# A change to a kernel

A Trainium2 kernel in raw Bass. Each change is traced through the code before it is run; then its result is given, and at the end why.

## The inputs

From the reference program:

~~~python
D_MODEL = 2048
BATCH = 1
SEQ = 256
DEPTH = 1
DEC_BATCH = 8
DEC_SEQ = 8
PAST_LEN = 256
PAGE_SIZE = 128
N_HEADS = 16
HEAD_DIM = D_MODEL // N_HEADS
KV_HEADS = 4
Q_PER_KV = N_HEADS // KV_HEADS
IDX_HEADS = 16
IDX_DIM = 64
TOPK_MAX = 256
Q_BLOCK = 64
N_BUCKETS = 32
MAX_DISTANCE = 128
HG_EXPAND = 128
HG_HEADS = D_MODEL // HG_EXPAND
HG_DK = HG_EXPAND
HG_DV = D_MODEL // HG_HEADS
HG_CHUNK = 32
MEM_LEN = 256
X_HEADS = 4
X_HEAD_DIM = D_MODEL // X_HEADS
D_FF = 11 * D_MODEL // 4
CONV_W = 3
EPS = 1e-6
A_WIDTH = N_HEADS * HEAD_DIM
KV_WIDTH = KV_HEADS * HEAD_DIM
B_WIDTH = HG_HEADS * HG_DV
HG_KWIDTH = HG_HEADS * HG_DK
MERGE_WIDTH = A_WIDTH
MIX_SIZES = (A_WIDTH, KV_WIDTH, KV_WIDTH, IDX_HEADS * IDX_DIM, IDX_HEADS, IDX_DIM,
             HG_KWIDTH, HG_KWIDTH, B_WIDTH, B_WIDTH, MERGE_WIDTH, MERGE_WIDTH)
MIX_WIDTH = sum(MIX_SIZES)
kernel_name = 'hybrid_dsa_hgrn2_memxattn_convffn_step'
~~~

The reference program's inputs, by name, type and shape:

~~~text
x_prompt: float32 [1, 256, 2048]
x_sample: float32 [8, 8, 2048]
mem_prompt: float32 [1, 256, 2048]
cache_k: float32 [1, 20, 128, 4, 128]
cache_v: float32 [1, 20, 128, 4, 128]
cache_idx_k: float32 [1, 20, 128, 64]
cache_mem_k: float32 [1, 8, 256, 4, 512]
cache_mem_v: float32 [1, 8, 256, 4, 512]
state_hgrn: float32 [1, 8, 16, 128, 128]
state_conv: float32 [1, 8, 2, 5632]
page_table: int32 [8, 2]
rel_bias: float32 [32, 16]
hg_lb: float32 [2, 2048]
g_pre_mix: float32 [1, 2048]
w_in: float32 [1, 2048, 16464]
hg_norm: float32 [1, 2048]
w_out: float32 [1, 2048, 2048]
g_post_mix: float32 [1, 2048]
g_pre_x: float32 [1, 2048]
g_mem: float32 [1, 2048]
w_xq: float32 [1, 2048, 2048]
w_xk: float32 [1, 2048, 2048]
w_xv: float32 [1, 2048, 2048]
w_xo: float32 [1, 2048, 2048]
g_post_x: float32 [1, 2048]
g_pre_ffn: float32 [1, 2048]
w_up: float32 [1, 2048, 11264]
conv_w: float32 [1, 3, 5632]
conv_b: float32 [1, 5632]
w_down: float32 [1, 5632, 2048]
g_post_ffn: float32 [1, 2048]
~~~

## The kernel

This version passes the check below. Parts that the changes do not touch are left out, as marked.

~~~python
import math
from contextlib import ExitStack
import numpy as np
import concourse.bass as bass
from concourse import mybir
FP32 = mybir.dt.float32
FP32R = mybir.dt.float32r
I32 = mybir.dt.int32
ALU = mybir.AluOpType
ACT = mybir.ActivationFunctionType
AX = mybir.AxisListType
P = 128
D = 2048
KD = D // P
SEQ = 256
DB, DT = 8, 8
NS = DB * DT
T = SEQ + NS
MEM = 256
PAGE = 128
NPG = 2
PAST = PAGE * NPG
POOL = 20
KVH, QPK, H = 4, 4, 16
IDX = 64
L_S = PAST + DT
TOPK_P, TOPK_S = 64, 66
PAD_S = -TOPK_S % 8
NB, NHG = 32, 16
XH, XD = 4, 4
FF = 5632
FT = FF // P
LV = 7
LVS = 3
R = 4
DOWN_K = FT // R
ARENA = 53184 - R * KD * P - KD * T
EPS = 1e-6
NEG = -1e30
O_Q, O_K, O_V, O_IQ, O_IW, O_IK = 0, 2048, 2560, 3072, 4096, 4112
O_HQ, O_HF, O_HI, O_HG, O_GA, O_GB = 4176, 6224, 8272, 10320, 12368, 14416
DIST0 = PAST + DT - 1
NDIST = 392
PAR_ROWS = (P, 120, 88)
PAR_DMAS = 14
BIAS_DMAS = 1 + 2 * H
HEAD_STEPS = 41
def parameter_rows(A):
    vec = [(0, 16 * i, A[n]) for i, n in enumerate(("g_pre_mix", "hg_norm", "g_post_mix", "g_pre_x", "g_mem",
                                                    "g_post_x", "g_pre_ffn", "g_post_ffn"))]
    vec += [(1, 0, A["hg_lb"][0:1]), (1, 16, A["hg_lb"][1:2]), (1, 32, A["conv_b"]), (1, 76, A["conv_w"][0, 0:1]),
            (2, 0, A["conv_w"][0, 1:2]), (2, 44, A["conv_w"][0, 2:3])]
    return [(g, r, v.rearrange("o (k p) -> (o k) p", p=P)) for g, r, v in vec]
CONST = {}
# ... lines 55 to 58 left out
    CONST[_name] = (_at, _cols)
    _at += _cols
NCONST = _at
def shape_constants():
    c = np.zeros((P, NCONST), np.float32)
    def put(name, a):
        o, n = CONST[name]
        a = np.asarray(a, np.float32).reshape(a.shape[0], n)
        c[:a.shape[0], o:o + n] = a
# ... lines 68 to 100 left out
    def __init__(self, eng, sem):
        self.eng, self.sem, self.base, self.n = eng, sem, 0, 0
    def did(self, ins):
        ins.then_inc(self.sem, 1)
        self.n += 1
    def sync(self):
        self.eng.wait_ge(self.sem, self.base + self.n)
    def then(self, ins):
        self.did(ins)
        self.sync()
    def enter(self, it, per):
        self.start, self.per = self.base + self.n, per
        self.base, self.n = self.start + it * per, 0
    def leave(self, count):
        assert self.n == self.per, (self.n, self.per)
        self.base, self.n = self.start + count * self.per, 0
def hybrid_layer(nc, A, O, const_dram):
    ctx = ExitStack()
    with ctx:
        def sem(name):
            return ctx.enter_context(nc.semaphore(name))
        ds = bass.ds
        ring_at = -(-nc.sbuf_base // 64) * 64
        ring = ctx.enter_context(nc.sbuf_tensor("ring", [P, R, KD, P], FP32))[:]
        h_at = ring_at + 4 * R * KD * P
        hT = ctx.enter_context(nc.sbuf_tensor("h", [P, KD, T], FP32))[:]
        arena_at = h_at + 4 * KD * T
        arena = ctx.enter_context(nc.sbuf_tensor("arena", [P, ARENA], FP32))
        pages = ctx.enter_context(nc.sbuf_tensor("pages", [1, DB * NPG], I32))
        psum = ctx.enter_context(nc.psum_tensor("psum", [P, 8 * 512], FP32))
        bias_dram = nc.dram_tensor("bias_by_distance", (H, P, NDIST), FP32, kind="Internal").ap()
        top = [0]
        def take(*shape):
            n = int(np.prod(shape))
            a = arena[:, top[0]:top[0] + n]
            top[0] += n
            assert top[0] <= ARENA
            if len(shape) == 2:
                a = a.rearrange("p (a b) -> p a b", a=shape[0])
            elif len(shape) == 3:
                a = a.rearrange("p (a b c) -> p a b c", a=shape[0], b=shape[1])
            return a
        def alias(name, offset, *shape):
            return nc.alloc_sbuf_tensor_at(name, [P] + list(shape), FP32R, offset=offset)[:]
        h_lo = alias("h_low", h_at, KD, T)
        w_lo = alias("w_low", ring_at, R, KD, P)
        SPLIT_AT = ARENA - KD * T - 2 * KD * P
        x_hi = alias("x_high", arena_at + 4 * SPLIT_AT, KD, T)
        w_hi = alias("w_high", arena_at + 4 * (SPLIT_AT + KD * T), 2, KD, P)
        def bank(i, n=1):
            return psum[:, 512 * i:512 * (i + n)]
        consts = take(NCONST)
        def const(name, rows=P):
            o, n = CONST[name]
            return consts[0:rows, o:o + n]
        ident, ones = const("ident"), const("ones")
# ... lines 157 to 169 left out
        BASE = top[0]
        G_PRE_MIX, G_HG, G_POST_MIX, G_PRE_X, G_MEM, G_POST_X, G_PRE_FFN, G_POST_FFN = \
# ... lines 172 to 174 left out
        MIX = top[0]
# ... lines 176 to 184 left out
        top[0] = C0
# ... lines 186 to 202 left out
        top[0] = C0
        x_rows = take(3, D)
        TA = top[0]
        top[0] = C0 - 1024 - 4096
        top[0] = C0 + 1024
# ... lines 208 to 220 left out
        top[0] = C0 - 4096
# ... lines 222 to 224 left out
        top[0] = TA
# ... lines 226 to 229 left out
        top[0] = MIX
# ... lines 231 to 233 left out
        vh = take(3, P)
# ... lines 235 to 239 left out
        qb = take(T)
        ke = take(T)
        keN = take(3, P)
        s1 = take(P)
        s2 = take(P)
        v_m = take(DB, P)
        s_new = take(DB, P)
        gate = take(3, T)
        hgr = take(T)
        osq = take(T)
        o_n = take(T)
        o_r = take(T)
        pcol = take(3)
        assert top[0] <= SPLIT_AT
        top[0] = CONST["causal"][0]
        s_old = take(2, DB, P)
        f_e = take(T)
        xs_hi, xs_lo = [alias(name, arena_at + 4 * (top[0] + P * i), P) for i, name in enumerate(("xs_high", "xs_low"))]
        assert top[0] + 2 * P <= CONST["scan_keep"][0]
        top[0] = BASE
        qx = take(KD, T)
        top[0] = MIX + KD * T
        kx = take(2, 2, D)
        assert top[0] <= SPLIT_AT
        top[0] = CONST["level"][0]
        kxT = take(2, XD, P)
        top[0] = MIX
        sxT = take(2, 4 * MEM // 4)
        px = take(2, MEM)
        pxT = take(2, MEM)
        pp = take(2, XH, MEM)
# ... lines 271 to 273 left out
        top[0] = BASE
        yT = take(FT, T)
        top[0] = BASE + 3 * D
        conv_rows = take(FF)
        assert top[0] <= BASE + FT * T
        top[0] = CONST["level"][0]
        conv_old = take(FT, 16)
        top[0] = BASE + FT * T
# ... lines 282 to 290 left out
        top[0] = BASE
        y_rows = take(3, D)
        S = {n: sem(n) for n in """
            x_loaded mem_loaded const_loaded par_loaded pages_loaded wik_loaded ikpage_loaded rel_loaded
            slab_used bank_free act_step dve_step pool_step small_set
            sumsq_done var_ready seed_ready diag_ready par_T par_evac lb_max lb_exp
            row_T x_evac h_evac m_evac
            ik_mm ik_evac idx_zero iw_T iw_evac idx_mm idx_free page_T page_evac dup_ready iqs_ready
            sidx_mm sidx_relu sidx_sum selected out_T out_evac out_sent memo_sent
            bias_mm bias_evac bias_stored bias_loaded
            q_staged v_staged bm_ready s_mm s_read s_max s_exp s_prob p_T p_evac pv_mm o_evac
            kv_loaded0 kv_loaded1 kt_T kt_evac b_staged
            f_ready logf_ready d_ready e_ready qk_ready a_mm aT_ready ke_T keN_ready s1_mm s1_ready st_mm
            vm_ready o_mm osq_ready ss_mm v_ready r_seed st_ready state_sent head_done pcol_ready
            sold_loaded0 sold_loaded1
            n_sum n_mm n_var n_seed n_t n_x n_sq n_h slab_hi slab_lo in_hi in_lo h_low xs_ready
            kx_loaded0 kx_loaded1 kx_T kx_edve kx_eact kx_used sx_evac sx_T sx_max sx_exp sx_prob sx_pT sx_pevac
            px_max px_exp px_prob px_T px_evac vx_mm vx_evac
            conv_loaded conv_T conv_evac ctx_ready c_ready g_ready y_done cn_T cn_evac xo_T xo_edve xo_eact final_sent
            """.split()}
        N = type("Semaphores", (), S)
        slab_ready = [sem(f"slab{j}_ready") for j in range(R)]
        kv_loaded = [N.kv_loaded0, N.kv_loaded1]
        sold_loaded = [N.sold_loaded0, N.sold_loaded1]
        kx_loaded = [N.kx_loaded0, N.kx_loaded1]
        w_in = A["w_in"][0].rearrange("(k p) n -> p k n", p=P)
        B_IQ, B_K, B_V, B_QQ, B_MEM = 0, 8, 12, 16, 32
        B_HG = 64
        B_OUT = B_HG + 6 * NHG
        B_XQ, B_XO = B_OUT + KD, B_OUT + 2 * KD
        B_UP = B_XO + KD
        B_DOWN = B_UP + 2 * FT
        B_END = B_DOWN + R * KD
        IN_HG, IN_OUT = 0, 4
        IN_XQ = IN_OUT + 4
        IN_XO = IN_XQ + KD
        IN_UP = IN_XO + 4
        FREE = 2
        ATT_S = float(P) ** -0.5
        X_S = float(512) ** -0.5
        TOK = [(0, P), (P, P), (SEQ, NS)]
# ... lines 332 to 347 left out
        def two_back(it, per, g):
            return it * per + max(g - 1, 0)
        block = ctx.enter_context(nc.Block())
        @block.sync
        def _(sp):
# ... lines 353 to 355 left out
            def slab(s, j, src):
                sp.wait_ge(N.slab_used, s - (R - 1))
                sp.dma_start(ring[:, j], src).then_inc(slab_ready[j], 16)
            def stretch(s0, tiles, w, col):
                with sp.Fori(0, tiles // R) as it:
                    for j in range(R):
                        slab(it * R + s0 + j, j, w[:, :, ds(it * (R * P) + col + j * P, P)])
# ... lines 363 to 372 left out
            with sp.Fori(0, NHG // 2) as it:
                for e in range(2):
                    for g, col in enumerate((O_HF, O_HQ, O_HI, O_HG, O_GA, O_GB)):
                        n = 6 * e + g
                        slab(it * 12 + B_HG + n, n % R, w_in[:, :, ds(it * (2 * P) + col + e * P, P)])
                        if g == 4:
                            sp.wait_ge(N.head_done, two_back(it, 2, e))
                            sp.dma_start(s_old[:, e], hg_in[ds(it * 2 + e, 1)].rearrange("o c b v -> (o c) b v"))\
                              .then_inc(sold_loaded[e], 16)
            stretch(B_OUT, 16, A["w_out"][0].rearrange("(k p) n -> p k n", p=P), 0)
            sp.wait_ge(N.head_done, NHG)
            sp.wait_ge(N.state_sent, 32 * NHG)
            for n in range(2):
# ... lines 386 to 415 left out
            with sp.Fori(0, KD) as it:
                for j in range(R):
                    sp.wait_ge(N.slab_used, it * R + B_DOWN + j - (R - 1))
                    sp.dma_start(ring[:, j, 0:DOWN_K], w_down[:, j * DOWN_K:(j + 1) * DOWN_K, ds(it * P, P)])\
                      .then_inc(slab_ready[j], 16)
# ... lines 421 to 430 left out
        def _(pe):
            mm, tr = nc.tensor.matmul, nc.tensor.transpose
            def project(s0, tiles, rhs, n=T):
                with pe.Fori(0, tiles // R) as it:
                    for j in range(R):
                        pe.wait_ge(slab_ready[j], it * 16 + 16 * (s0 // R + 1))
                        pe.wait_ge(N.bank_free, it * R + s0 + j + FREE - 1)
                        for k in range(KD):
                            last = mm(bank(j % 2)[:, 0:n], ring[:, j, k, :], rhs[:, k, :], start=k == 0, stop=k == KD - 1)
                        last.then_inc(N.slab_used, 1)
            def three_products(j, lo):
                for k in range(KD):
                    wh = w_hi[:, j % 2, k, :]
                    mm(bank(j % 2)[:, 0:T], wh, x_hi[:, k, :], start=k == 0, stop=False)
                    mm(bank(j % 2)[:, 0:T], wh, lo[:, k, :], start=False, stop=False)
                    last = mm(bank(j % 2)[:, 0:T], w_lo[:, j, k, :], x_hi[:, k, :], start=False, stop=k == KD - 1)
                return last
            def project_split(s0, tiles, lo):
                with pe.Fori(0, tiles // R) as it:
                    for j in range(R):
                        pe.wait_ge(N.slab_lo, it * R + s0 - B_HG + j + 1)
                        pe.wait_ge(N.bank_free, it * R + s0 + j + FREE - 1)
                        three_products(j, lo).then_inc(N.slab_used, 1)
            def project_rows(s_ready, j, free, xx, tiles):
                pe.wait_ge(slab_ready[j], s_ready)
                pe.wait_ge(N.bank_free, free)
                for m, (t0, rows) in enumerate(tiles):
                    for k in range(KD):
                        last = mm(bank(j % 2)[0:rows, m * P:(m + 1) * P], xx[:, k, t0:t0 + rows], ring[:, j, k, :],
                                  start=k == 0, stop=k == KD - 1)
                last.then_inc(N.slab_used, 1)
# ... lines 462 to 520 left out
            def sample_scores(b):
                if b >= 2:
                    pe.wait_ge(N.sidx_relu, b - 1)
                mm(bank(6 + b % 2)[:, 0:L_S], iq_s[:, b], ik_all[:, b], start=True, stop=True).then_inc(N.sidx_mm, 1)
            def sample_sum(b):
                pe.wait_ge(N.sidx_relu, b + 1)
                mm(bank(2)[0:NS, 0:L_S], w_sel[:, b], relu_s[:, b % 2], start=b == 0, stop=b == DB - 1)\
                    .then_inc(N.sidx_sum, 1)
# ... lines 529 to 546 left out
            def scores(it, g):
                pe.wait_ge(N.s_read, two_back(it, QPK, g))
                b = bank(2 + g % 2)
                mm(b[:, 0:P], qs[:, g, 0:P], kT[:, ds(it, 1), 0:P].rearrange("p o k -> p (o k)"), start=True, stop=True)
                mm(b[:, P:3 * P], qs[:, g, P:SEQ], kT[:, ds(it, 1), 0:SEQ].rearrange("p o k -> p (o k)"),
                   start=True, stop=True).then_inc(N.s_mm, 1)
            def weigh(it, g):
                pe.wait_ge(N.s_prob, it * QPK + g + 1)
                pe.wait_ge(N.p_evac, two_back(it, QPK, g))
                b = bank(4 + g % 2)
                for i, (src) in enumerate((0, P, 2 * P)):
                    last = tr(b[:, i * P:(i + 1) * P], prob[:, g % 2, src:src + P], ident)
                last.then_inc(N.p_T, 1)
                pe.wait_ge(N.p_evac, it * QPK + g + 1)
                pe.wait_ge(N.o_evac, two_back(it, QPK, g))
                o = bank(6 + g % 2)
                mm(o[:, 0:SEQ], vs[:, 0], probT[:, g % 2, 0:SEQ], start=True, stop=False)
                mm(o[:, P:SEQ], vs[:, 1], probT[:, g % 2, SEQ:384], start=False, stop=True).then_inc(N.pv_mm, 1)
            pe.wait_ge(N.bias_evac, 1)
            with pe.Fori(0, KVH) as it:
# ... lines 567 to 573 left out
            with pe.Fori(0, DB // 2) as it:
                for e in range(2):
# ... lines 576 to 599 left out
                    for i in range(2):
                        tr(bank(5)[:, i * P:(i + 1) * P], prob[:, e, i * P:(i + 1) * P], ident)
                    tr(bank(5)[0:NS, 2 * P:3 * P], prob[:, e, PAST:T], ident).then_inc(N.p_T, 1)
                    pe.wait_ge(N.p_evac, n1 + H)
                    pe.wait_ge(N.o_evac, it * 2 + e + H)
# ... lines 605 to 610 left out
                                  probT[0:NS, e, 2 * P + 32 * h:2 * P + 32 * h + 32], start=False, stop=True)
                    last.then_inc(N.pv_mm, 1)
            pe.wait_ge(N.o_evac, H + DB)
            def head(it, e):
                k1 = it * 2 + e + 1
                def tile(g):
                    n = 6 * e + g
                    pe.wait_ge(N.slab_lo, it * 12 + n + 1)
                    pe.wait_ge(N.bank_free, it * 12 + B_HG + n + FREE - 1)
                    return n % R
                def project_one(g):
                    three_products(tile(g), h_lo).then_inc(N.slab_used, 1)
                def project_values(g):
                    j = tile(g)
                    xh, xl = x_hi.rearrange("p k t -> p (k t)"), h_lo.rearrange("p k t -> p (k t)")
                    for m, (t0, _) in enumerate(TOK):
                        out = bank(j % 2)[:, m * P:(m + 1) * P]
                        for k in range(KD):
                            a, b_ = (xs_hi, xs_lo) if m == 2 and k == KD - 1 else \
                                [x[:, k * T + t0:k * T + t0 + P] for x in (xh, xl)]
                            mm(out, a, w_hi[:, j % 2, k, :], start=k == 0, stop=False)
                            mm(out, a, w_lo[:, j, k, :], start=False, stop=False)
                            last = mm(out, b_, w_hi[:, j % 2, k, :], start=False, stop=k == KD - 1)
                    last.then_inc(N.slab_used, 1)
                project_one(0)
                project_one(1)
                project_values(2)
                project_one(3)
                pe.wait_ge(N.head_done, it * 2 + e)
                pe.wait_ge(N.qk_ready, k1)
                for b in range(2):
                    c = slice(b * P, (b + 1) * P)
                    for l in range(LV + 1):
                        kk, qq = (lev[:, l, c], levq[:, l, c]) if l < LV else (f_k[:, c], hq[:, c])
                        last = mm(bank(2 + 2 * b + l // 4)[:, (l % 4) * P:(l % 4 + 1) * P], kk, qq, start=True, stop=True)
                    last.then_inc(N.a_mm, 1)
                for l in range(LVS + 1):
                    kk, qq = (lev[:, l, SEQ:T], levq[:, l, SEQ:T]) if l < LVS else (f_k[:, SEQ:T], hq[:, SEQ:T])
                    last = mm(bank(6)[0:NS, l * NS:(l + 1) * NS], kk, qq, start=True, stop=True)
                last.then_inc(N.a_mm, 1)
                for m, (t0, rows) in enumerate(TOK):
                    last = tr(bank(7)[0:rows, m * P:(m + 1) * P], ke[:, t0:t0 + rows], ident)
                last.then_inc(N.ke_T, 1)
                project_one(4)
                pe.wait_ge(N.keN_ready, k1)
                pe.wait_ge(N.aT_ready, k1)
                mm(bank(4)[:, 0:P], keN[:, 0], vh[:, 0], start=True, stop=True).then_inc(N.s1_mm, 1)
                mm(bank(5)[:, 0:P], keN[:, 1], vh[:, 1], start=True, stop=True)
                pe.wait_ge(N.vm_ready, k1)
                for i in range(2):
                    last = mm(bank(2 + i)[:, 0:512], keN[0:NS, 2], v_m[0:NS, 4 * i:4 * i + 4, :], start=True, stop=True)
                last.then_inc(N.st_mm, 1)
                o = bank(6)
                mm(o[:, 0:P], vh[:, 0], a_T[:, 0], start=True, stop=True)
                mm(o[:, P:SEQ], vh[:, 1], a_T[:, 1], start=True, stop=False)
                pe.wait_ge(N.s1_ready, k1)
                mm(o[:, P:SEQ], s1, qb[:, P:SEQ], start=False, stop=True)
                mm(o[:, SEQ:T], vh[0:NS, 2], a_T[0:NS, 2, 0:NS], start=True, stop=False, skip_group_check=True)
                pe.wait_ge(sold_loaded[e], it * 16 + 16)
                for b in range(DB):
                    c = slice(SEQ + b * DT, SEQ + (b + 1) * DT)
                    last = mm(o[:, c], s_old[:, e, b], qb[:, c], start=False, stop=b == DB - 1, skip_group_check=True)
                last.then_inc(N.o_mm, 1)
                project_one(5)
                pe.wait_ge(N.osq_ready, k1)
                mm(bank(7)[:, 0:T], ones, osq, start=True, stop=True).then_inc(N.ss_mm, 1)
            pe.wait_ge(N.in_lo, 4)
            pe.wait_ge(N.xs_ready, 2)
            with pe.Fori(0, NHG // 2) as it:
                head(it, 0)
                head(it, 1)
            def norm_sums(i, pre):
                pe.wait_ge(N.n_sum, i + 1)
                mm(bank(2)[:, 0:T], ones, sqacc, start=True, stop=True).then_inc(N.n_mm, 1)
                if pre:
                    for f in range(KD):
                        pe.wait_ge(N.n_sq, i * KD + f + 1)
                        last = mm(bank(3)[:, 0:T], ones, sqbuf[:, f % 2], start=f == 0, stop=f == KD - 1)
                        last.then_inc(N.n_mm, 1)
            pe.wait_ge(N.head_done, NHG)
            pe.wait_ge(N.in_lo, 8)
            project_split(B_OUT, 16, zq_lo)
            norm_sums(0, True)
            pe.wait_ge(N.h_low, KD)
            project_split(B_XQ, 16, h_lo)
            pe.wait_ge(N.bank_free, B_XQ + KD + FREE)
            def chunk_T(c, e):
                for dt in range(XD):
                    last = tr(bank(2 + c % 2)[:, dt * P:(dt + 1) * P],
                              kx[:, e, c % 2, (c // 2) * 512 + dt * P:(c // 2) * 512 + (dt + 1) * P], ident)
                last.then_inc(N.kx_T, 1)
            def chunk_evac_wait(half, c):
                pe.wait_ge(N.kx_eact if c % 2 else N.kx_edve, half + c // 2 + 1)
            def sample_chunk(it, e, c):
                chunk_evac_wait((it * 2 + e) * 4, c)
                x, mt = c // 2, c % 2
                for dt in range(XD):
                    last = mm(bank(0)[:, ds(it * 64 + mt * 256 + e * 32 + x * 8, 8)], kxT[:, mt, dt],
                              qx[:, 4 * x + dt, ds(it * 16 + SEQ + e * DT, DT)], start=dt == 0, stop=dt == XD - 1)
                if c == 7:
                    last.then_inc(N.kx_used, 1)
# ... lines 712 to 719 left out
            def prompt_chunk(c):
                chunk_evac_wait(32, c)
                x, mt = c // 2, c % 2
                for qt in range(2):
                    for dt in range(XD):
                        last = mm(bank(4 + 2 * qt + x // 2)[:, (x % 2) * 256 + mt * P:(x % 2) * 256 + (mt + 1) * P],
                                  qx[:, 4 * x + dt, qt * P:(qt + 1) * P], kxT[:, mt, dt], start=dt == 0, stop=dt == XD - 1)
                if c == 7:
                    last.then_inc(N.kx_used, 1)
# ... lines 729 to 774 left out
            pe.wait_ge(N.vx_evac, 16 + DB)
            pe.wait_ge(N.in_lo, 12)
            project_split(B_XO, 16, zq_lo)
            norm_sums(1, True)
# ... lines 779 to 782 left out
            last.then_inc(N.conv_T, 1)
            pe.wait_ge(N.h_low, 2 * KD)
            project_split(B_UP, 2 * FT, h_lo)
            pe.wait_ge(N.y_done, FT)
            with pe.Fori(0, KD // 2) as it:
                for e in range(2):
                    pe.wait_ge(N.bank_free, it * 2 + B_DOWN + e + FREE - 1)
                    for j in range(R):
                        pe.wait_ge(slab_ready[j], it * 32 + 16 * (B_DOWN // R + e + 1))
                        for k in range(DOWN_K):
                            kk = j * DOWN_K + k
                            last = mm(bank(e)[:, 0:T], ring[:, j, k, :], yT[:, kk, :], start=kk == 0, stop=kk == FT - 1)
                        last.then_inc(N.slab_used, 1)
            norm_sums(2, False)
            for f in range(FT):
# ... lines 798 to 801 left out
                if c == 3:
                    last.then_inc(N.cn_T, 1)
            pe.wait_ge(N.n_x, 3 * KD)
            i = 0
            for m, (t0, rows) in enumerate(TOK):
                for g in range(4):
                    if i >= 2:
                        pe.wait_ge(N.xo_eact if i % 2 else N.xo_edve, (i - 2) // 2 + 1)
                    for c in range(4):
                        last = tr(bank(6 + i % 2)[0:rows, c * P:(c + 1) * P], xT[:, 4 * g + c, t0:t0 + rows], ident)
# ... lines 812 to 814 left out
        def _(dve):
            V = nc.vector
            st = Steps(dve, N.dve_step)
            def refine(r, v, tmp):
                st.then(V.tensor_tensor(tmp, r, r, ALU.mult))
                st.then(V.tensor_tensor(tmp, tmp, v, ALU.mult))
                st.then(V.tensor_scalar(tmp, tmp, -0.5, 1.5, ALU.mult, ALU.add))
                return V.tensor_tensor(r, r, tmp, ALU.mult)
# ... lines 823 to 884 left out
            def top(w, rounds, rows):
                for _ in range(rounds):
                    st.then(V.max(best[0:rows], w))
                    st.then(V.match_replace(w, best[0:rows], w, -3e38))
# ... lines 889 to 914 left out
            def logits(it, g):
                dve.wait_ge(N.s_mm, it * QPK + g + 1)
                dve.wait_ge(N.bm_ready, it * 8 + 2 * g + 2)
                V.scalar_tensor_tensor(logit[:, g % 2], bank(2 + g % 2)[:, 0:384], ATT_S, bm[:, g % 2], ALU.mult, ALU.add)\
                    .then_inc(N.s_read, 1)
                dve.wait_ge(N.s_read, it * QPK + g + 1)
                st.did(V.tensor_reduce(smx[:, g, 0:1], logit[:, g % 2, 0:P], AX.X, ALU.max, negate=True))
                V.tensor_reduce(smx[:, g, 1:2], logit[:, g % 2, P:384], AX.X, ALU.max, negate=True).then_inc(N.s_max, 1)
            def normalise(it, g):
                dve.wait_ge(N.s_exp, it * QPK + g + 1)
                st.then(V.reciprocal(smx[:, 4 + g, 2:4], smx[:, g, 2:4]))
                st.did(V.tensor_scalar(prob[:, g % 2, 0:P], prob[:, g % 2, 0:P], smx[:, 4 + g, 2:3], None, ALU.mult))
                V.tensor_scalar(prob[:, g % 2, P:384], prob[:, g % 2, P:384], smx[:, 4 + g, 3:4], None, ALU.mult)\
                    .then_inc(N.s_prob, 1)
# ... lines 929 to 953 left out
            def slab_low(n, j):
                dve.wait_ge(N.slab_hi, n - B_HG + 1)
                V.tensor_tensor(w_lo[:, j], ring[:, j], w_hi[:, j % 2].bitcast(FP32), ALU.subtract).then_inc(N.slab_lo, 1)
            def input_low(src, lo, q0, n0):
                for q in range(4):
                    c = slice(4 * q, 4 * q + 4)
                    dve.wait_ge(N.in_hi, n0 + q + 1)
                    V.tensor_tensor(lo[:, c], src[:, c], x_hi[:, c].bitcast(FP32), ALU.subtract).then_inc(N.in_lo, 1)
# ... lines 962 to 964 left out
            def bcast(a, n):
                return a.rearrange("p (o t) -> p o t", o=1).broadcast_to([P, n, a.shape[1]])
# ... lines 967 to 969 left out
                def low(g):
                    n = 6 * e + g + 2
                    slab_low(it * 12 + B_HG + n, n % R)
# ... lines 973 to 981 left out
                st.then(V.tensor_tensor_scan(f_b, const("scan_keep"), eb, 0.0, ALU.mult, ALU.add))
# ... lines 983 to 1054 left out
                def four(it):
                    for j in range(R):
                        y = hT[:, ds(it * R + j, 1)].rearrange("p o t -> p (o t)")
                        dve.wait_ge(N.bank_free, it * R + s0 + FREE + j + 1)
                        st.then(V.tensor_tensor(ntmp, y, y, ALU.mult))
                        st.then(V.tensor_tensor(sqacc, sqacc, ntmp, ALU.add))
                        slab_low(it * R + s0 + j + 2, (j + 2) % R)
# ... lines 1062 to 1066 left out
            def squares(i, free0):
                st.then(V.memset(sqacc, 0.0))
                with dve.Fori(0, KD // 2) as it:
                    st.enter(it, 4)
                    for e in range(2):
                        y = hT[:, ds(it * 2 + e, 1)].rearrange("p o t -> p (o t)")
                        dve.wait_ge(N.bank_free, it * 2 + free0 + e + 1)
                        st.then(V.tensor_tensor(ntmp, y, y, ALU.mult))
                        st.then(V.tensor_tensor(sqacc, sqacc, ntmp, ALU.add))
                st.leave(KD // 2)
                V.memset(rstd[:, 0:1], 0.0).then_inc(N.n_sum, 1)
# ... lines 1078 to 1099 left out
            def evac_even(it, e, n0):
                for c in range(0, 8, 2):
                    cc = n0 + c if it is None else it * 16 + 8 * e + c
                    dve.wait_ge(N.kx_T, cc + 1)
                    V.tensor_copy(kxT[:, 0].rearrange("p a b -> p (a b)"), bank(2)).then_inc(N.kx_edve, 1)
# ... lines 1105 to 1182 left out
        def _(act):
            F = nc.scalar.activation
            st = Steps(act, N.act_step)
            act.dma_start(consts, const_dram).then_inc(N.const_loaded, 16)
            def met():
                act.wait_ge(N.const_loaded, 16)
# ... lines 1189 to 1213 left out
            def evacuate(s0, tiles, dst, n=T):
                with act.Fori(0, tiles // 2) as it:
                    for e in range(2):
                        act.wait_ge(N.slab_used, it * 2 + s0 + e + 1)
                        met()
                        F(dst[:, ds(it * 2 + e, 1), 0:n].rearrange("p o t -> p (o t)"), bank(e)[:, 0:n], ACT.Copy)\
                            .then_inc(N.bank_free, 1)
# ... lines 1221 to 1229 left out
            for j in range(R):
                act.wait_ge(N.slab_used, B_V + j + 1)
                F(vN[:, 0:2, j * P:(j + 1) * P], bank(j % 2)[:, 0:2 * P].rearrange("p (m c) -> p m c", m=2), ACT.Copy)
                F(vN[0:NS, 2, j * P:(j + 1) * P], bank(j % 2)[0:NS, 2 * P:3 * P], ACT.Copy).then_inc(N.bank_free, 1)
# ... lines 1234 to 1251 left out
            for which, dst in ((0, new_mk), (1, new_mv)):
                with act.Fori(0, 4) as it:
                    act.wait_ge(N.memo_sent, it * 16 + 64 * which)
                    for j in range(R):
                        act.wait_ge(N.slab_used, it * R + B_MEM + 16 * which + j + 1)
                        F(mem_out[:, :, j * P:(j + 1) * P], bank(j % 2)[:, 0:2 * P].rearrange("p (m c) -> p m c", m=2), ACT.Copy)\
                            .then_inc(N.bank_free, 1)
                    act.wait_ge(N.bank_free, it * R + B_MEM + 16 * which + R + FREE)
                    act.dma_start(dst[:, :, ds(it * 512, 512)], mem_out).then_inc(N.memo_sent, 16)
            act.wait_ge(N.memo_sent, 128)
            def exps(it, g):
                act.wait_ge(N.s_max, it * QPK + g + 1)
                act.wait_ge(N.p_T, two_back(it, QPK, g))
                F(prob[:, g % 2, 0:P], logit[:, g % 2, 0:P], ACT.Exp, bias=smx[:, g, 0:1], accum_out=smx[:, g, 2:3])
                F(prob[:, g % 2, P:384], logit[:, g % 2, P:384], ACT.Exp, bias=smx[:, g, 1:2],
                  accum_out=smx[:, g, 3:4]).then_inc(N.s_exp, 1)
            def copies(it, g):
                act.wait_ge(N.p_T, it * QPK + g + 1)
                F(probT[:, g % 2], bank(4 + g % 2)[:, 0:384], ACT.Copy).then_inc(N.p_evac, 1)
                met()
                act.wait_ge(N.pv_mm, it * QPK + g + 1)
                F(zq[:, ds(it * QPK + g, 1), 0:SEQ].rearrange("p o t -> p (o t)"), bank(6 + g % 2)[:, 0:SEQ], ACT.Copy)\
                    .then_inc(N.o_evac, 1)
# ... lines 1275 to 1305 left out
            def slab_high(j, ready):
                act.wait_ge(slab_ready[j], ready)
                F(w_hi[:, j % 2], ring[:, j], ACT.Copy).then_inc(N.slab_hi, 1)
            def first_highs(n):
                for j in range(2):
                    slab_high(j, 16 * (n // R + 1))
            def evacuate_split(s0, dst, more=True):
                def four(it, last):
                    for j in range(R):
                        n = s0 + j + 2
                        act.wait_ge(N.slab_used, it * R + s0 + j + 1)
                        met()
                        F(dst[:, ds(it * R + j, 1), 0:T].rearrange("p o t -> p (o t)"), bank(j % 2)[:, 0:T], ACT.Copy)\
                            .then_inc(N.bank_free, 1)
                        if j < 2 or not last:
                            slab_high(n % R, it * 16 + 16 * (n // R + 1))
# ... lines 1322 to 1325 left out
            def input_high(src):
                for q in range(4):
                    F(x_hi[:, 4 * q:4 * q + 4], src[:, 4 * q:4 * q + 4], ACT.Copy).then_inc(N.in_hi, 1)
            act.wait_ge(N.o_evac, H + DB)
            first_highs(B_HG)
            input_high(hT)
            def head(it, e):
                k1 = it * 2 + e + 1
                s0 = it * 12 + B_HG + 6 * e
                def high(g):
                    n = B_HG + 6 * e + g + 2
                    slab_high(n % R, it * 48 + 16 * (n // R + 1))
                def b(g):
                    return bank((6 * e + g) % 2)
                act.wait_ge(N.slab_used, s0 + 1)
                F(f_e, b(0)[:, 0:T], ACT.Exp, scale=-1.0).then_inc(N.bank_free, 1)
                high(0)
                act.wait_ge(N.f_ready, k1)
                F(eb, f_e, ACT.Ln).then_inc(N.logf_ready, 1)
                act.wait_ge(N.slab_used, s0 + 2)
                F(hq, b(1)[:, 0:T], ACT.Copy).then_inc(N.bank_free, 1)
                high(1)
                act.wait_ge(N.d_ready, k1)
                st.did(F(lev[:, 0:LVS], lev[:, 0:LVS], ACT.Exp))
                st.did(F(lev[:, LVS:LV, 0:SEQ], lev[:, LVS:LV, 0:SEQ], ACT.Exp))
                st.did(F(ke, ke, ACT.Exp))
                F(eb, f_b, ACT.Exp).then_inc(N.e_ready, 1)
                act.wait_ge(N.slab_used, s0 + 3)
                st.did(F(vh[:, 0:2], b(2)[:, 0:2 * P].rearrange("p (m c) -> p m c", m=2), ACT.Copy))
                F(vh[0:NS, 2], b(2)[0:NS, 2 * P:3 * P], ACT.Copy).then_inc(N.bank_free, 1)
                high(2)
                act.wait_ge(N.slab_used, s0 + 4)
                act.wait_ge(N.head_done, it * 2 + e)
                st.did(F(hgr, b(3)[:, 0:T], ACT.Copy))
                F(gate[:, 2], b(3)[:, 0:T], ACT.Exp, scale=-1.0).then_inc(N.bank_free, 1)
                high(3)
                act.wait_ge(N.ke_T, k1)
                st.did(F(keN[:, 0:2], bank(7)[:, 0:2 * P].rearrange("p (m c) -> p m c", m=2), ACT.Copy))
                F(keN[0:NS, 2], bank(7)[0:NS, 2 * P:3 * P], ACT.Copy).then_inc(N.keN_ready, 1)
                act.wait_ge(N.slab_used, s0 + 5)
                F(gate[:, 0], b(4)[:, 0:T], ACT.Exp, scale=-1.0).then_inc(N.bank_free, 1)
                high(4)
                act.wait_ge(N.s1_mm, k1)
                F(s1, bank(4)[:, 0:P], ACT.Copy).then_inc(N.s1_ready, 1)
                act.wait_ge(N.o_mm, k1)
                F(osq, bank(6)[:, 0:T], ACT.Square).then_inc(N.osq_ready, 1)
                act.wait_ge(N.slab_used, s0 + 6)
                F(gate[:, 1], b(5)[:, 0:T], ACT.Exp, scale=-1.0).then_inc(N.bank_free, 1)
                high(5)
                act.wait_ge(N.v_ready, k1)
                st.then(F(o_r, osq, ACT.Ln))
                F(o_r, o_r, ACT.Exp, scale=-0.5).then_inc(N.r_seed, 1)
# ... lines 1378 to 1382 left out
            def seed(nv):
                act.wait_ge(N.n_var, nv)
                st.then(F(rstd, var, ACT.Ln))
                F(rstd, rstd, ACT.Exp, scale=-0.5).then_inc(N.n_seed, 1)
            def norm(i, nv, mmv, pre):
                seed(nv)
                if pre:
                    for f in range(KD):
                        act.wait_ge(N.n_x, i * KD + f + 1)
                        if f >= 2:
                            act.wait_ge(N.n_mm, mmv + f - 1)
                        F(sqbuf[:, f % 2], xT[:, f], ACT.Square).then_inc(N.n_sq, 1)
                    seed(nv + 1)
                    for f in range(KD):
                        act.wait_ge(N.n_h, i * KD + f + 1)
                        F(x_hi[:, f], hT[:, f], ACT.Copy).then_inc(N.in_hi, 1)
            act.wait_ge(N.head_done, NHG)
            act.wait_ge(N.state_sent, 32 * NHG)
            input_high(zq)
            evacuate_split(B_OUT, hT)
            act.wait_ge(N.n_sum, 1)
            norm(0, 1, 1, True)
            evacuate_split(B_XQ, qx, more=False)
            def evac_odd(it, e, n0):
                for c in range(1, 8, 2):
                    cc = n0 + c if it is None else it * 16 + 8 * e + c
                    act.wait_ge(N.kx_T, cc + 1)
                    F(kxT[:, 1].rearrange("p a b -> p (a b)"), bank(3), ACT.Copy).then_inc(N.kx_eact, 1)
# ... lines 1411 to 1445 left out
            def conv_input(it, e, more):
                s0 = it * 4 + B_UP + 2 * e
                act.wait_ge(N.slab_used, s0 + 1)
                act.wait_ge(N.y_done, two_back(it, 2, e))
                F(a_ext[:, e, 2:SEQ + 2], bank(0)[:, 0:SEQ], ACT.Copy)
# ... lines 1451 to 1454 left out
                if more:
                    slab_high(j, ready)
                act.wait_ge(N.slab_used, s0 + 2)
                F(zb[:, e], bank(1)[:, 0:T], ACT.Copy).then_inc(N.bank_free, 1)
                if more:
                    slab_high(j + 1, ready)
                act.wait_ge(N.c_ready, it * 2 + e + 1)
                act.wait_ge(N.bank_free, s0 + 2 + FREE)
                F(gl[:, e], cv[:, e], ACT.Gelu_apprx_tanh).then_inc(N.g_ready, 1)
            with act.Fori(0, FT // 2 - 1) as it:
# ... lines 1465 to 1468 left out
            with act.Fori(0, KD // 2) as it:
                for e in range(2):
                    act.wait_ge(N.slab_used, it * 8 + B_DOWN + 4 * e + 4)
                    met()
                    F(hT[:, ds(it * 2 + e, 1)].rearrange("p o t -> p (o t)"), bank(e)[:, 0:T], ACT.Copy)\
# ... lines 1474 to 1484 left out
        def _(pool):
            G = nc.gpsimd
# ... lines 1487 to 1499 left out
            pool.wait_ge(N.out_evac, 5)
            pool.wait_ge(N.bank_free, B_QQ + FREE)
            for dst, src in ((new_k, key_out[:, 0:2]), (new_ks, key_out[0:NS, 2]), (new_v, vN[:, 0:2]),
                             (new_vs, vN[0:NS, 2]), (new_ik, ik_out[:, 0:2]), (new_iks, ik_out[0:NS, 2])):
# ... lines 1504 to 1509 left out
            def table(offset, ap):
                return bass.AP(tensor=bias_dram.tensor, offset=offset, ap=ap)
# ... lines 1512 to 1520 left out
            def page_loads(pool_it, e, first):
                for pg in range(NPG):
                    at = pool_it * 4 + (2 * e + pg) if not first else 2 * e + pg
                    src = pages[0:1, ds(at, 1)] if not first else pages[0:1, at:at + 1]
                    page = pool.value_load(src, min_val=0, max_val=POOL - 1)
                    for buf, cache in ((k_page, "cache_k"), (v_page, "cache_v")):
                        pool.dma_start(buf[:, e, pg, :], A[cache][0][ds(page, 1)].rearrange("o s h d -> (o s) (h d)"))\
                            .then_inc(kv_loaded[e], 16)
            pool.wait_ge(N.memo_sent, 128)
            for e in range(2):
                page_loads(0, e, True)
            with pool.Fori(0, KVH) as it:
                for g in range(QPK):
                    pool.wait_ge(N.s_read, two_back(it, QPK, g))
                    hrow = toep[:, ds(it * QPK + g, 1), :].rearrange("p o k -> p (o k)")
                    G.tensor_tensor(bm[:, g % 2, 0:P], hrow[:, P:SEQ], sel_p[:, 0, 0:P], ALU.add).then_inc(N.bm_ready, 1)
                    G.tensor_tensor(bm[:, g % 2, P:384], hrow, sel_p[:, 1, :], ALU.add).then_inc(N.bm_ready, 1)
            with pool.Fori(1, DB // 2) as it:
                for e in range(2):
                    pool.wait_ge(N.pv_mm, it * 2 + e + H - 1)
                    page_loads(it, e, False)
            pool.wait_ge(N.in_lo, 4)
            for xs, x in ((xs_hi, x_hi), (xs_lo, h_lo)):
                G.tensor_copy(xs[:, 0:NS], x[:, KD - 1, SEQ:T].bitcast(FP32))
                G.tensor_copy(xs[:, NS:P], x[:, KD - 1, 0:P - NS].bitcast(FP32)).then_inc(N.xs_ready, 1)
            with pool.Fori(0, NHG // 2) as it:
                for e in range(2):
                    k1 = it * 2 + e + 1
                    pool.wait_ge(N.head_done, it * 2 + e)
                    pool.wait_ge(N.o_evac, H + DB)
                    G.tensor_copy(pcol, head_par[:, ds(it * 2 + e, 1), :].rearrange("p o c -> p (o c)"))\
                        .then_inc(N.pcol_ready, 1)
                    pool.wait_ge(N.bank_free, it * 12 + B_HG + 6 * e + 3 + FREE)
                    G.tensor_tensor(v_m[0:NS], vh[0:NS, 2].rearrange("p (o v) -> p o v", o=1).broadcast_to([NS, DB, P]),
                                    const("seq_of", NS).rearrange("p (b o) -> p b o", o=1).broadcast_to([NS, DB, P]),
                                    ALU.mult).then_inc(N.vm_ready, 1)
                    pool.wait_ge(N.st_ready, k1)
                    pool.dma_start(hg_out_p[ds(it * 2 + e, 1)].rearrange("o c v -> (o c) v"), s2).then_inc(N.state_sent, 16)
                    pool.dma_start(hg_out_s[ds(it * 2 + e, 1)].rearrange("o c b v -> (o c) b v"), s_new)\
                        .then_inc(N.state_sent, 16)
            def h_low(n0):
                for f in range(KD):
                    pool.wait_ge(N.in_hi, n0 + f + 1)
                    G.tensor_tensor(h_lo[:, f], hT[:, f], x_hi[:, f].bitcast(FP32), ALU.subtract).then_inc(N.h_low, 1)
            def add_residual(i):
                for f in range(KD):
                    pool.wait_ge(N.n_t, i * KD + f + 1)
                    G.tensor_tensor(xT[:, f], xT[:, f], hT[:, f], ALU.add).then_inc(N.n_x, 1)
            add_residual(0)
            h_low(IN_XQ)
# ... lines 1571 to 1584 left out
OUT_SHAPES = {
# ... lines 1586 to 1592 left out
def kernel(**inputs):
# ... lines 1594 to 1597 left out
    for name, a in list(inputs.items()) + [("shape_constants", shape_constants())]:
        a = np.ascontiguousarray(a)
        arrays["in_" + name] = a
        A[name] = nc.dram_tensor("in_" + name, a.shape, mybir.dt.from_np(a.dtype), kind="ExternalInput").ap()
    O = {n: nc.dram_tensor("out_" + n, s, FP32, kind="ExternalOutput").ap() for n, s in OUT_SHAPES.items()}
# ... lines 1603 to 1606 left out
~~~

## The check

Each version is built for the chip and then run in the instruction-level simulator with its race detector on. The run must end, and the outputs must be finite and agree with the reference within bounds. A version can fail by a data race, a semaphore race, a deadlock, NaN or inf, wrong values, a read of memory that it has not written, or a refusal by the build. The simulator fills memory that was never written with NaN and refuses most reads of bytes that still belong to an earlier tile. The race detector takes semaphore waits and drains, with what follows from them, as order. Queue order serves between TensorE's matmuls and transposes, except in the row-tile case below; on another engine it does not order a compute instruction's write after an earlier compute instruction's read, whatever the distance. It also counts as data races, when nothing orders them, two engines on one PSUM bank and 32-partition quadrant, reads included; two matmuls from different row tiles of one tiling mode into one bank and quadrant; and two Pool instructions in which different Q7 cores both read or both write the same 16 partitions, the cores being counted from each operand's start partition. A wait on an engine's compute instruction covers its earlier compute instructions. Most reads of SBUF or PSUM bytes last written under another tensor's name are refused, padding included.

## Change 1, to the kernel above

~~~diff
--- before.py
+++ after.py
@@ -249,13 +249,13 @@
         osq = take(T)
         o_n = take(T)
         o_r = take(T)
+        vf = o_n
         pcol = take(3)
         assert top[0] <= SPLIT_AT
         top[0] = CONST["causal"][0]
         s_old = take(2, DB, P)
         f_e = take(T)
-        xs_hi, xs_lo = [alias(name, arena_at + 4 * (top[0] + P * i), P) for i, name in enumerate(("xs_high", "xs_low"))]
-        assert top[0] + 2 * P <= CONST["scan_keep"][0]
+        assert top[0] <= CONST["scan_keep"][0]
         top[0] = BASE
         qx = take(KD, T)
         top[0] = MIX + KD * T
@@ -303,7 +303,7 @@
             f_ready logf_ready d_ready e_ready qk_ready a_mm aT_ready ke_T keN_ready s1_mm s1_ready st_mm
             vm_ready o_mm osq_ready ss_mm v_ready r_seed st_ready state_sent head_done pcol_ready
             sold_loaded0 sold_loaded1
-            n_sum n_mm n_var n_seed n_t n_x n_sq n_h slab_hi slab_lo in_hi in_lo h_low xs_ready
+            n_sum n_mm n_var n_seed n_t n_x n_sq n_h slab_hi slab_lo in_hi in_lo h_low v_T v_evac
             kx_loaded0 kx_loaded1 kx_T kx_edve kx_eact kx_used sx_evac sx_T sx_max sx_exp sx_prob sx_pT sx_pevac
             px_max px_exp px_prob px_T px_evac vx_mm vx_evac
             conv_loaded conv_T conv_evac ctx_ready c_ready g_ready y_done cn_T cn_evac xo_T xo_edve xo_eact final_sent
@@ -620,23 +620,15 @@
                     return n % R
                 def project_one(g):
                     three_products(tile(g), h_lo).then_inc(N.slab_used, 1)
-                def project_values(g):
-                    j = tile(g)
-                    xh, xl = x_hi.rearrange("p k t -> p (k t)"), h_lo.rearrange("p k t -> p (k t)")
-                    for m, (t0, _) in enumerate(TOK):
-                        out = bank(j % 2)[:, m * P:(m + 1) * P]
-                        for k in range(KD):
-                            a, b_ = (xs_hi, xs_lo) if m == 2 and k == KD - 1 else \
-                                [x[:, k * T + t0:k * T + t0 + P] for x in (xh, xl)]
-                            mm(out, a, w_hi[:, j % 2, k, :], start=k == 0, stop=False)
-                            mm(out, a, w_lo[:, j, k, :], start=False, stop=False)
-                            last = mm(out, b_, w_hi[:, j % 2, k, :], start=False, stop=k == KD - 1)
-                    last.then_inc(N.slab_used, 1)
                 project_one(0)
                 project_one(1)
-                project_values(2)
+                project_one(2)
                 project_one(3)
                 pe.wait_ge(N.head_done, it * 2 + e)
+                pe.wait_ge(N.bank_free, it * 12 + B_HG + 6 * e + 3 + FREE)
+                for m, (t0, rows) in enumerate(TOK):
+                    last = tr(bank(7)[0:rows, m * P:(m + 1) * P], vf[:, t0:t0 + rows], ident)
+                last.then_inc(N.v_T, 1)
                 pe.wait_ge(N.qk_ready, k1)
                 for b in range(2):
                     c = slice(b * P, (b + 1) * P)
@@ -648,6 +640,7 @@
                     kk, qq = (lev[:, l, SEQ:T], levq[:, l, SEQ:T]) if l < LVS else (f_k[:, SEQ:T], hq[:, SEQ:T])
                     last = mm(bank(6)[0:NS, l * NS:(l + 1) * NS], kk, qq, start=True, stop=True)
                 last.then_inc(N.a_mm, 1)
+                pe.wait_ge(N.v_evac, k1)
                 for m, (t0, rows) in enumerate(TOK):
                     last = tr(bank(7)[0:rows, m * P:(m + 1) * P], ke[:, t0:t0 + rows], ident)
                 last.then_inc(N.ke_T, 1)
@@ -675,7 +668,6 @@
                 pe.wait_ge(N.osq_ready, k1)
                 mm(bank(7)[:, 0:T], ones, osq, start=True, stop=True).then_inc(N.ss_mm, 1)
             pe.wait_ge(N.in_lo, 4)
-            pe.wait_ge(N.xs_ready, 2)
             with pe.Fori(0, NHG // 2) as it:
                 head(it, 0)
                 head(it, 1)
@@ -1351,13 +1343,15 @@
                 st.did(F(ke, ke, ACT.Exp))
                 F(eb, f_b, ACT.Exp).then_inc(N.e_ready, 1)
                 act.wait_ge(N.slab_used, s0 + 3)
-                st.did(F(vh[:, 0:2], b(2)[:, 0:2 * P].rearrange("p (m c) -> p m c", m=2), ACT.Copy))
-                F(vh[0:NS, 2], b(2)[0:NS, 2 * P:3 * P], ACT.Copy).then_inc(N.bank_free, 1)
+                act.wait_ge(N.head_done, it * 2 + e)
+                F(vf, b(2)[:, 0:T], ACT.Copy).then_inc(N.bank_free, 1)
                 high(2)
                 act.wait_ge(N.slab_used, s0 + 4)
-                act.wait_ge(N.head_done, it * 2 + e)
                 st.did(F(hgr, b(3)[:, 0:T], ACT.Copy))
                 F(gate[:, 2], b(3)[:, 0:T], ACT.Exp, scale=-1.0).then_inc(N.bank_free, 1)
+                act.wait_ge(N.v_T, k1)
+                st.did(F(vh[:, 0:2], bank(7)[:, 0:2 * P].rearrange("p (m c) -> p m c", m=2), ACT.Copy))
+                F(vh[0:NS, 2], bank(7)[0:NS, 2 * P:3 * P], ACT.Copy).then_inc(N.v_evac, 1)
                 high(3)
                 act.wait_ge(N.ke_T, k1)
                 st.did(F(keN[:, 0:2], bank(7)[:, 0:2 * P].rearrange("p (m c) -> p m c", m=2), ACT.Copy))
@@ -1539,10 +1533,6 @@
                 for e in range(2):
                     pool.wait_ge(N.pv_mm, it * 2 + e + H - 1)
                     page_loads(it, e, False)
-            pool.wait_ge(N.in_lo, 4)
-            for xs, x in ((xs_hi, x_hi), (xs_lo, h_lo)):
-                G.tensor_copy(xs[:, 0:NS], x[:, KD - 1, SEQ:T].bitcast(FP32))
-                G.tensor_copy(xs[:, NS:P], x[:, KD - 1, 0:P - NS].bitcast(FP32)).then_inc(N.xs_ready, 1)
             with pool.Fori(0, NHG // 2) as it:
                 for e in range(2):
                     k1 = it * 2 + e + 1
@@ -1550,7 +1540,7 @@
                     pool.wait_ge(N.o_evac, H + DB)
                     G.tensor_copy(pcol, head_par[:, ds(it * 2 + e, 1), :].rearrange("p o c -> p (o c)"))\
                         .then_inc(N.pcol_ready, 1)
-                    pool.wait_ge(N.bank_free, it * 12 + B_HG + 6 * e + 3 + FREE)
+                    pool.wait_ge(N.v_evac, k1)
                     G.tensor_tensor(v_m[0:NS], vh[0:NS, 2].rearrange("p (o v) -> p o v", o=1).broadcast_to([NS, DB, P]),
                                     const("seq_of", NS).rearrange("p (b o) -> p b o", o=1).broadcast_to([NS, DB, P]),
                                     ALU.mult).then_inc(N.vm_ready, 1)
~~~

### Trace

**1. The hunks in order.**
- Allocation: `vf = o_n` is a second name for an arena buffer of T = 320 columns. The `xs_hi`/`xs_lo` aliases go and the assert bounds `f_e` only.
- Names: `xs_ready` goes, `v_T` and `v_evac` come.
- PE head: `project_values(2)` becomes `project_one(2)`; a `bank_free` wait and three transposes of `vf` into bank 7 are added, with `v_T`.
- PE head, before the `ke` transposes: `pe.wait_ge(N.v_evac, k1)`.
- PE before the loop: the `xs_ready` wait goes.
- ACT head: the `head_done` wait moves from tile 3 to tile 2; tile 2 is copied to `vf`; `vh` is now filled from bank 7 after `v_T`.
- Pool: the `xs` copies go; `v_m` waits on `v_evac` rather than `bank_free`.

**2. Layout of the new value tile.** `three_products` does `mm(bank(j % 2)[:, 0:T], wh, x_hi[:, k, :], ...)`. The stationary operand is the weight, so the result is 128 value columns on partitions by 320 tokens. The old form had tokens on partitions. The transposes use `vf[:, t0:t0 + rows]` for (0,128), (128,128), (256,64), giving `[rows, 128]` at columns m·128 of bank 7: 384 columns, under 512. ACT copies columns 0:256 to `vh[:, 0:2]` and `[0:64, 256:384]` to `vh[0:NS, 2]`. These are the old contents of `vh`. The products hi·hi, hi·lo and lo·hi are the same three terms, so precision is unchanged in kind. Every `vh` reader of the third block uses `0:NS` only.

**3. Banks of tile 2.** For e = 0, n = 2, j = 2, bank 0; for e = 1, n = 8, j = 0, bank 0. ACT's `b(2)` is `(6e+2) % 2` = 0 in both cases. The output has 320 columns and ACT reads `[:, 0:T]`, so no unwritten column is read. `slab_used` still rises once per tile.

**4. Does the PE wait cover the `vf` write?** Tile index s waits for `s + FREE - 1`, meaning tile s−2 has been evacuated; so evacuating tile m brings `bank_free` to m + 1 + FREE. For head (it, e) tile 2 is m = 12it + B_HG + 6e + 2, which needs 12it + B_HG + 6e + 3 + FREE. The added wait is that number. With B_HG = 64: head 0 waits for 69, head 1 for 75, head 15 (it = 7, e = 1) for 159. The increment hangs on `F(vf, ...)` itself, so completion is meant. Reads of `vf` are ordered.

**5. Who else touches `o_n`?** ACT now waits `head_done, it*2+e` before writing it. For head 1 that is 1, the completion of head 0, the same condition under which `hgr` and `gate[:, 2]` are overwritten. In the other direction, the DVE lines that write `o_n` are left out. By its name and its place beside `osq` and `o_r`, it belongs to the output norm, after `o_mm` or `r_seed`. PE issues `o_mm` after the `vf` transposes, so a DVE write behind either wait is ordered after the PE reads. An early scratch use of `o_n` is not shown and is not assumed. At head 0 `head_done >= 0` is free, but ACT has already passed `o_evac, H + DB`, and tile 2's `slab_used` stands behind DVE's first head work, so attention buffers in the area have finished.

**6. Bank 7 users.** Within a head the order is: v transposes, ke transposes, then `ones` × `osq`. The v transposes follow `pe.wait_ge(N.head_done, it*2+e)`, after which the previous head's sum in bank 7 has been consumed, since `v_ready`/`r_seed` lead to `head_done`. Head 0 follows `pe.wait_ge(N.o_evac, H + DB)`, which drains the attention outputs in banks 6 and 7. ACT reads bank 7 only after `v_T >= k1`. The ke transposes write bank 7 only after `v_evac >= k1`, attached to the second ACT copy; a wait on it covers the first as well. Between v and ke, PE writes banks 2 to 6 only, so no bank conflict with ACT's read arises.

**7. Is `has_written` a danger?** The Trainium skill's page on PSUM says a group's first matmul clears the bits of its bank and quadrants. Nothing in bank 7 accumulates across these groups: each transpose stands alone and the norm sum is one matmul with `start=True`. No open group is broken.

**8. Can the moved `head_done` wait close a cycle?** ACT at tile 2 of head k waits for head k−1 to finish. Head k−1 needs `ss_mm`, issued by PE after `project_one(5)` of head k−1, plus ACT's `r_seed` of head k−1, all earlier in their queues. `project_one(5)` needs slab_lo of its tile, from `high(3)`, and `low(5)` uses `high(5)`, both in head k−1. Nothing ACT does after the moved wait in head k is required by them as printed. PE cannot be stuck before it: at the start of head k it runs ahead with tiles 0 and 1 only.

**9. Can ACT's `v_T` wait close a cycle?** `v_T` needs `project_one(3)`, `head_done` and tile 2's evacuation. Tile 3 needs slab_lo from `low(1)`, which needs `high(1)`, already issued, and tile 1's evacuation, also issued. `high(3)` now follows `v_T`; it prepares tile 5, which PE needs only at `project_one(5)`. DVE may block in `low(3)` until then, but `low(1)` comes before it. PE issues the v transposes ahead of `qk_ready`, so that DVE result is not a condition. Next, PE waits `v_evac`; ACT raises it right after `v_T`. Then ACT waits `ke_T`, which PE gives after `v_evac`. The chain runs forwards.

**10. `vh` reuse.** Readers of the previous `vh` are PE's matmuls and Pool's `v_m`. PE is past its own by issuing `v_T`, and it waited `vm_ready` for the earlier head, which covers Pool. Then `v_T` orders ACT's write. The new readers: PE has waited `v_evac`; Pool waits `v_evac, k1`. One increment per head makes k1 exact: 1, 2, …, 16. Pool's `v_m` overwrite stands behind its own `head_done` wait, and the previous `st_mm` precedes that.

**11. Removed code.** PE's `xs_ready` wait protected only `xs_hi`/`xs_lo`, which the printed readers no longer touch; `x_hi` and `h_lo` remain covered by `in_lo >= 4`, since DVE waited `in_hi` first. Pool's dropped `in_lo` wait is followed by `pcol`, guarded by `head_done` and `o_evac`; Pool's later h_low(IN_XQ) waits `in_hi` at later counts, after all heads.

**12. ACT step counts.** Removed: one `st.did` for `vh`; added: one for `vh`. The per-head total stays at seven among the printed lines (two `lev`, `ke`, `hgr`, `vh`, `keN`, `o_r`), so a `leave` assertion still holds.

**13. Legality and space.** ACT reads PSUM fp32 and writes SBUF; PE reads `vf` fp32 with `ident` in fp32, as it does `ke`. No new arena bytes. Semaphores: 137 names plus four slab ones before, one more now.

**14. Weighing.** No printed line yields a fault. The riskiest access is ACT's write of `vf` over `o_n`, closed by `act.wait_ge(N.head_done, it * 2 + e)`, with PE's reads closed by the `bank_free` wait. The residue is the hidden DVE use of `o_n`: an early write there would be a data race. The forecast is a pass.

Verdict before the run: it passes the check (chance of passing: 84 in 100).

### Result

The version passed the check.

## Why change 1 passed

A near version failed with a data race:

~~~text
PsumBankConflict: PSUM bank conflict (core 0): PE WRITE(psum) and the earlier Activation READ(psum) both use PSUM bank 6, partitions 0-31, and nothing orders them: the earlier instruction is Activation instruction #308 and engine PE is only synchronized with Activation instructions through #303.
Prior Instruction I-6783 : ACT Activation wait:S[v_T]>=R[Activation_tmp_6751] out=[dt.float32@arena_set+18296:[[39872, 128], [1, 256]]] in=[dt.float32@psum_set+3328:[[4096, 128], [1, 256]], 0, 1, 0] func=ActivationFunctionType.Copy  update:S[act_step]++1
[cut]
~~~

From that version to this one:

~~~diff
--- before.py
+++ after.py
@@ -628,5 +628,5 @@
                 pe.wait_ge(N.bank_free, it * 12 + B_HG + 6 * e + 3 + FREE)
                 for m, (t0, rows) in enumerate(TOK):
-                    last = tr(bank(6 + m // 2)[0:rows, (256, 384, 384)[m]:(384, 512, 512)[m]], vf[:, t0:t0 + rows], ident)
+                    last = tr(bank(7)[0:rows, m * P:(m + 1) * P], vf[:, t0:t0 + rows], ident)
                 last.then_inc(N.v_T, 1)
                 pe.wait_ge(N.qk_ready, k1)
@@ -641,9 +641,9 @@
                     last = mm(bank(6)[0:NS, l * NS:(l + 1) * NS], kk, qq, start=True, stop=True)
                 last.then_inc(N.a_mm, 1)
+                pe.wait_ge(N.v_evac, k1)
                 for m, (t0, rows) in enumerate(TOK):
                     last = tr(bank(7)[0:rows, m * P:(m + 1) * P], ke[:, t0:t0 + rows], ident)
                 last.then_inc(N.ke_T, 1)
                 project_one(4)
-                pe.wait_ge(N.v_evac, k1)
                 pe.wait_ge(N.keN_ready, k1)
                 pe.wait_ge(N.aT_ready, k1)
@@ -1350,8 +1350,8 @@
                 st.did(F(hgr, b(3)[:, 0:T], ACT.Copy))
                 F(gate[:, 2], b(3)[:, 0:T], ACT.Exp, scale=-1.0).then_inc(N.bank_free, 1)
+                act.wait_ge(N.v_T, k1)
+                st.did(F(vh[:, 0:2], bank(7)[:, 0:2 * P].rearrange("p (m c) -> p m c", m=2), ACT.Copy))
+                F(vh[0:NS, 2], bank(7)[0:NS, 2 * P:3 * P], ACT.Copy).then_inc(N.v_evac, 1)
                 high(3)
-                act.wait_ge(N.v_T, k1)
-                st.did(F(vh[:, 0:2], bank(6)[:, 2 * P:4 * P].rearrange("p (m c) -> p m c", m=2), ACT.Copy))
-                F(vh[0:NS, 2], bank(7)[0:NS, 3 * P:4 * P], ACT.Copy).then_inc(N.v_evac, 1)
                 act.wait_ge(N.ke_T, k1)
                 st.did(F(keN[:, 0:2], bank(7)[:, 0:2 * P].rearrange("p (m c) -> p m c", m=2), ACT.Copy))
~~~

The easiest break is PE re-entering the PSUM bank that ACT is still draining. The passing version puts all three value transposes into `bank(7)`. Between `v_T` and `v_evac`, PE writes only banks 2 to 6 (`bank(2 + 2 * b + l // 4)` and `bank(6)[0:NS, ...]`). Its next write to bank 7, the `ke` transposes, stands behind `pe.wait_ge(N.v_evac, k1)`. That increment sits on the second ACT copy, and a wait on an engine's compute instruction covers its earlier compute instructions.

The near version put two transposes in bank 6, columns 256 to 512. The blamed read is at `psum_set+3328` = 6·512 + 256 and waits on `v_T`: it is the ACT copy from `bank(6)[:, 2 * P:4 * P]`. `v_evac` was awaited only after `project_one(4)`. The conflicting PE write is cut from the message; likely it is the level matmuls into `bank(6)[0:NS, ...]`. Disjoint columns do not help: the check, the message and the Trainium skill's page on PSUM all judge by bank and quadrant. The same late wait also left the `ke` transposes in bank 7 unordered with the copy of columns 384 to 512 (read from the code; the message shown does not report it).

On a chip. No chip run of this version is shown, and a pass in the simulator leaves that open.

The trace in hindsight. The forecast was right. Step 6 decided it: PE writes banks 2 to 6 between the two transposes, and `v_evac` guards the return to bank 7.

Step 8's "it runs ahead with tiles 0 and 1 only" is not true of the order in PE's queue. `project_one(2)` and `project_one(3)` also precede PE's `head_done` wait, and their `bank_free` waits need only tiles 0 and 1 evacuated, as step 9 itself says for tile 3, though their `slab_lo` waits hold them until DVE's `low(0)` and `low(1)` of head k. The absence of a cycle still holds: `ss_mm` of head k−1 is earlier in PE's queue.

Steps 5 and 6 leaned on left-out DVE lines for `o_n` and for the consumption of `ss_mm`. The pass settles under the check the open doubt of an early `o_n` write.

To carry over. When a change routes a new transpose through a PSUM bank that is already in use, list every later PE write to that bank and 32-partition quadrant, whatever its columns, and check that each one stands behind the wait for the evacuating copy.
